# A change to a kernel

A Trainium2 kernel in Tile for eight cores. Each change is traced through the code before it is run; then its result is given, and at the end why.

## The inputs

From the reference program:

~~~python
D_MODEL = 1024
BATCH = 1
SEQ = 1024
DEPTH = 1
PLE_DIM = 256
CONV_HEADS = 8
CONV_HEAD_DIM = 64
CONV_WIDTH = CONV_HEADS * CONV_HEAD_DIM
CONV_K = 3
MLA_HEADS = 8
Q_LORA = 256
KV_LORA = 128
QK_NOPE = 64
QK_ROPE = 32
V_HEAD = 64
MLA_WIDTH = MLA_HEADS * V_HEAD
D_MIX = CONV_WIDTH + MLA_WIDTH
D_IN = 3 * CONV_WIDTH + Q_LORA + KV_LORA + QK_ROPE
D_FF = 2816
FFN_CONV_K = 3
Q_BLOCK = 128
ROPE_THETA = 10000.0
EPS = 1e-6
kernel_name = "hybrid_shortconv_mla_convffn_ple"
_first_inputs = setup_float32
_narrow_inputs = setup_float32
~~~

The reference program's inputs, by name, type and shape, before any split over the cores:

~~~text
x: bfloat16 [1, 1024, 1024]
p: bfloat16 [1, 1, 1024, 256]
norm_mix_g: bfloat16 [1, 1024]
w_in: bfloat16 [1, 1024, 1952]
conv_w: bfloat16 [1, 3, 512]
q_norm_g: bfloat16 [1, 256]
w_uq: bfloat16 [1, 256, 768]
kv_norm_g: bfloat16 [1, 128]
w_ukv: bfloat16 [1, 128, 1024]
w_o: bfloat16 [1, 1024, 1024]
norm_ffn_g: bfloat16 [1, 1024]
w_up: bfloat16 [1, 1024, 5632]
ffn_conv_w: bfloat16 [1, 3, 5632]
ffn_conv_b: bfloat16 [1, 5632]
w_down: bfloat16 [1, 2816, 1024]
ple_norm_g: bfloat16 [1, 1024]
w_ple_gate: bfloat16 [1, 1024, 1024]
w_ple_proj: bfloat16 [1, 256, 1024]
final_norm_g: bfloat16 [1024]
~~~

## The kernel

This version passes the check below.

~~~python
import ml_dtypes
import numpy as np
import concourse.bass as bass
import concourse.tile as tile
from concourse import mybir
from concourse.libnrt import CoreAddress, get_dma_mask_from_physical, logical_to_physical_core_id
BF = mybir.dt.bfloat16
F32 = mybir.dt.float32
ALU = mybir.AluOpType
ACTF = mybir.ActivationFunctionType
AX = mybir.AxisListType
G8 = [list(range(8))]
D = 1024
T = 128
NH = 8
EPS = 1e-6
DFF = 2816
FS = DFF // 8
CT = [(0, 128), (128, 128), (256, 96)]
def input_shard_spec():
    sh = ("core_a", "core_b", "hbm")
    return {"p": (None, None, sh, None)}
def kernel(tc, ins, outs):
    nc = tc.nc
    out = outs[0]
    pid = nc.partition_id()
    E = mybir.EngineType
    pos = np.arange(1024, dtype=np.float32)
    inv = (10000.0 ** (-np.arange(0, 32, 2, dtype=np.float32) / 32)).astype(np.float32)
    ang = pos[:, None] * inv[None, :]
    cos, sin = np.cos(ang), np.sin(ang)
    tbl = np.concatenate([cos, cos, -sin, sin], axis=1).astype(np.float32)
    tbl_d = nc.inline_tensor(tbl, name="ropetbl")
    hm = np.ones((8, 128, 2), dtype=np.float32)
    hm[0, :, 0] = 0.0
    hm[7, :, 1] = 0.0
    hm_d = nc.inline_tensor(hm, name="halomask")
    id_d = nc.inline_tensor(np.eye(128).astype(ml_dtypes.bfloat16), name="identb")
    x, p = ins["x"], ins["p"]
    w_in = ins["w_in"][0].rearrange("(kt k) n -> k kt n", k=128)
    from contextlib import ExitStack
    with ExitStack() as es:
        cst = es.enter_context(tc.sbuf_pool(name="cst", bufs=1))
        wts = es.enter_context(tc.sbuf_pool(name="wts", bufs=1))
        act = es.enter_context(tc.sbuf_pool(name="act", bufs=1))
        def after(i, j):
            tc.add_manual_dep(i.ins, j.ins.name, mybir.DependencyInfo(mybir.DependencyClass.Sync, mybir.DependencyReason.DATA),
                              reason="keep the DMA engines free for the exchange")
        nc.scalar.preload_act_table(ACTF.Exp)
        ident = cst.tile([128, 128], BF, name="ident")
        nc.scalar.dma_start(out=ident[:], in_=id_d[:, :])
        rows = cst.tile([8, 128], BF, name="rows")
        nc.scalar.dma_start(out=rows[0:8, :], in_=ins["norm_mix_g"][0].rearrange("(a b) -> a b", b=128))
        XH = act.tile([2, D], BF, name="XH", tag="fct", bufs=4)
        nc.scalar.dma_start(out=XH[0:1, :], in_=x[0, bass.ds((pid * T + 1023) % 1024, 1), :])
        nc.scalar.dma_start(out=XH[1:2, :], in_=x[0, bass.ds((pid * T + 128) % 1024, 1), :])
        wlat = wts.tile([128, 8, 416], BF, name="wlat")
        nc.sync.dma_start(out=wlat[:, 0:4, :], in_=w_in[:, 0:4, 1536:1952])
        X = act.tile([128, D], BF, name="X")
        nc.sync.dma_start(out=X[:], in_=x[0, bass.ds(pid * T, T), :])
        nc.sync.dma_start(out=wlat[:, 4:8, :], in_=w_in[:, 4:8, 1536:1952])
        wukv = wts.tile([128, 1024], BF, name="wukv")
        nc.sync.dma_start(out=wukv[:], in_=ins["w_ukv"][0])
        rows1 = cst.tile([16, 128], BF, name="rows1")
        nc.sync.dma_start(out=rows1[0:1, :], in_=ins["kv_norm_g"][0].rearrange("(a b) -> a b", b=128))
        tb = cst.tile([128, 64], F32, name="tb")
        nc.sync.dma_start(out=tb[:], in_=tbl_d[bass.ds(pid * T, T), :])
        nc.sync.dma_start(out=rows1[1:3, :], in_=ins["q_norm_g"][0].rearrange("(a b) -> a b", b=128))
        nc.sync.dma_start(out=rows1[3:15, :], in_=ins["conv_w"][0].rearrange("k (j b) -> (k j) b", b=128))
        hmk = cst.tile([128, 2], F32, name="hmk")
        nc.sync.dma_start(out=hmk[:], in_=hm_d[bass.ds(pid, 1), :, :].rearrange("o a b -> (o a) b"))
        wuq = wts.tile([128, 2, 768], BF, name="wuq")
        nc.sync.dma_start(out=wuq[:], in_=ins["w_uq"][0].rearrange("(kt k) n -> k kt n", k=128))
        late = []
        def big(nm):
            return wts.tile([128, 2048], BF, tag="big", bufs=16, name=nm)
        rows2 = cst.tile([16, 128], BF, name="rows2")
        frow = cst.tile([8, FS], BF, name="frow")
        P_t = act.tile([128, 256], BF, name="P_t")
        smalls = [(rows2[off:off + 8, :], src[0].rearrange("(a b) -> a b", b=128))
                  for off, src in ((0, ins["norm_ffn_g"]), (8, ins["ple_norm_g"]))]
        for gu in range(2):
            smalls.append((frow[gu * 4:gu * 4 + 3, :], ins["ffn_conv_w"][0][:, bass.ds(pid * FS + gu * DFF, FS)]))
            smalls.append((frow[gu * 4 + 3:gu * 4 + 4, :], ins["ffn_conv_b"][0:1, bass.ds(pid * FS + gu * DFF, FS)]))
        smalls.append((P_t[:], p[0, 0]))
        def small():
            if smalls:
                o, i_ = smalls.pop(0)
                late.append(nc.sync.dma_start(out=o, in_=i_))
        wcv = []
        for jh in range(2):
            vs = [None] * 3
            for i in (0, 2, 1):
                v = big(f"wcv{jh}{i}")[:].rearrange("k (kt n) -> k kt n", kt=8)
                dm = nc.sync.dma_start(out=v, in_=w_in[:, :, i * 512 + jh * 256:i * 512 + (jh + 1) * 256])
                vs[i] = v
                if jh == 1 or i == 1:
                    late.append(dm)
                    if jh == 1:
                        small()
            wcv.append(vs)
        wo = []
        w_o = ins["w_o"][0].rearrange("(kt k) n -> k kt n", k=128)
        wo = [None] * 8
        for i in (0, 2, 1, 3):
            v = big(f"wo{i}")[:].rearrange("k (kt n) -> k kt n", kt=2)
            late.append(nc.sync.dma_start(out=v, in_=w_o[:, i * 2:(i + 1) * 2, :]))
            small()
            wo[2 * i:2 * i + 2] = [v[:, 0, :], v[:, 1, :]]
        wup = wts.tile([128, 2, 8, FS], BF, name="wup")
        w_up = ins["w_up"][0].rearrange("(kt k) n -> k kt n", k=128)
        for gu in range(2):
            late.append(nc.sync.dma_start(out=wup[:, gu], in_=w_up[:, :, bass.ds(pid * FS + gu * DFF, FS)]))
        wpp = wts.tile([128, 2, D], BF, name="wpp")
        late.append(nc.sync.dma_start(out=wpp[:], in_=ins["w_ple_proj"][0].rearrange("(kt k) n -> k kt n", k=128)))
        wd = []
        w_down = ins["w_down"][0].rearrange("(r c) n -> c r n", r=8)
        late2, late3, late4, late5 = [], [], [], []
        for i, (c0, cn) in enumerate(CT):
            hs = []
            for j in range(4):
                if i == 2 and j == 3:
                    break
                v = big(f"wd{i}{j}")[:].rearrange("k (r n) -> k r n", r=2)
                dms = [nc.sync.dma_start(out=v[0:cn], in_=w_down[c0:c0 + cn, j * 2:(j + 1) * 2, :])]
                if i == 2:
                    dms.append(nc.sync.dma_start(out=v[96:128], in_=w_down[c0 + 32 * j:c0 + 32 * j + 32, 6:8, :]))
                (late2 if i < 2 else late3).extend(dms)
                hs += [v[:, 0, :], v[:, 1, :]]
            wd.append(hs)
        wg = []
        w_gt = ins["w_ple_gate"][0].rearrange("(kt k) n -> k kt n", k=128)
        for i in range(4):
            v = big(f"wg{i}")[:].rearrange("k (kt n) -> k kt n", kt=2)
            (late4 if i < 2 else late5).append(nc.sync.dma_start(out=v, in_=w_gt[:, i * 2:(i + 1) * 2, :]))
            wg += [v[:, 0, :], v[:, 1, :]]
        gfin = wts.tile([128, D], BF, name="gfin")
        late5.append(nc.sync.dma_start(out=gfin[:], in_=ins["final_norm_g"].rearrange("(o n) -> o n", o=1).broadcast_to([128, D])))
        mhalf = cst.tile([128, 2], F32, name="mhalf")
        nc.gpsimd.memset(mhalf[:], -0.5)
        def rstd_of(ms, n=128, nm="", add=None):
            r = act.tile([n, 1], F32, name="rstd" + nm)
            if add is not None:
                me = act.tile([n, 1], F32, name="mse" + nm)
                nc.gpsimd.tensor_scalar(out=me[:], in0=ms, scalar1=add, scalar2=None, op0=ALU.add)
                ms = me[:]
            nc.gpsimd.tensor_tensor(out=r[:], in0=ms, in1=mhalf[0:n, 0:1], op=ALU.pow)
            return r
        junk = act.tile([128, D], BF, name="junk")
        KH = [(0, 2), (2, 4), (4, 8)]
        kTh = [act.tile([98, 8, b - a, T], BF, name=f"kT{a}") for a, b in KH]
        kOf = [(i, h - a) for i, (a, b) in enumerate(KH) for h in range(a, b)]
        vA = act.tile([128, 8, 520], BF, name="vA")
        qT = act.tile([98, 8, T], BF, name="qT")
        yT = act.tile([128, 8, T], BF, name="yT")
        x2 = act.tile([128, D], F32, name="x2")
        wtmp = cst.tile([128, 1], F32, name="wtmp")
        pj = act.tile([128, D], F32, name="pj")
        ALL = {E.PE, E.DVE, E.Activation}
        SC = 96.0 ** -0.5
        zz = act.tile([128, 512], BF, name="zz", tag="pt", bufs=4)
        nc.gpsimd.memset(zz[:], 0.0)
        ones = act.tile([128, 128], F32, name="ones")
        nc.gpsimd.memset(ones[:], 1.0)
        kO = act.tile([98, 8, T], BF, name="kO")
        nc.gpsimd.memset(kO[96:98, :, :], 1.0)
        vO = act.tile([128, 8, 65], BF, name="vO")
        nc.gpsimd.memset(vO[:, :, 64:65], 1.0)
        kvs = ExitStack()
        cc = kvs.enter_context(tc.collective(replica_groups=G8, shared_outs=[k[:] for k in kTh] + [vA[:]], sems=4))
        wu8 = wukv[:].rearrange("l (h c) -> l h c", h=8)
        wq8 = wuq[:].rearrange("l k (h c) -> l k h c", h=8)
        with tc.psum_pool(name="ps1", bufs=1) as ps, tc.manual_schedule(engines=ALL | {E.Pool}):
            def tpose(dst, src, n=128):
                nc.tensor.transpose(dst, src, ident[0:n, 0:n])
            gv = cst.tile([128, 40], F32, name="gv")
            fcw = cst.tile([128, 3, 8], F32, name="fcw")
            vp = ps.tile([128, 40], BF, name="vp", tag="tp", bufs=2)
            lp = ps.tile([128, 512], F32, name="mm", bufs=5)
            cv0 = ps.tile([128, 3, 130], F32, name="cv")
            def spin(n, w=390):
                for _ in range(n):
                    nc.tensor.matmul(cv0[:].rearrange("a b c -> a (b c)")[:, 0:w], zz[:, 0:128], zz[:, 0:w], start=True, stop=True)
            spin(8)
            tpose(vp[:, 0:8], rows[0:8, :], 8)
            hT = act.tile([128, 8, 128], BF, name="hT")
            hTn = act.tile([128, 8, 130], BF, name="hTn")
            hpA = ps.tile([128, 5, 128], BF, name="tp", bufs=2)
            hpB = ps.tile([128, 3, 128], BF, name="tp", bufs=2)
            ms = act.tile([128, 2], F32, name="ms")
            nc.vector.tensor_tensor_reduce(out=junk[:, 0:512], in0=X[:, 0:512], in1=X[:, 0:512], scale=1.0 / D, scalar=EPS,
                                           op0=ALU.mult, op1=ALU.add, accum_out=ms[:, 0:1])
            nc.scalar.activation(junk[:, 512:1024], X[:, 512:1024], ACTF.Square, scale=float(D) ** -0.5, accum_out=ms[:, 1:2])
            nc.scalar.copy(gv[:, 0:8], vp[:, 0:8])
            msx = act.tile([128, 1], F32, name="msx")
            nc.gpsimd.tensor_tensor(out=msx[:], in0=ms[:, 0:1], in1=ms[:, 1:2], op=ALU.add)
            rs = rstd_of(msx[:], nm="x")
            for kt in range(8):
                tpose((hpA[:, kt, :] if kt < 5 else hpB[:, kt - 5, :]), X[:, kt * 128:(kt + 1) * 128])
            for a, b in ((0, 3), (3, 5)):
                nc.vector.tensor_tensor(out=hT[:, a:b, :], in0=hpA[:, a:b, :],
                                        in1=gv[:, a:b].unsqueeze(2).broadcast_to([128, b - a, 128]), op=ALU.mult)
            for kt in range(5, 8):
                nc.scalar.activation(hT[:, kt, :], hpB[:, kt - 5, :], ACTF.Copy, scale=gv[:, kt:kt + 1])
            def rstd_lat(m, nm):
                me = act.tile([128, 1], F32, name="mse" + nm)
                nc.gpsimd.tensor_scalar(out=me[:], in0=msx[:], scalar1=EPS, scalar2=m, op0=ALU.mult, op1=ALU.add)
                return rstd_of(me[:], nm=nm)
            spin(2)
            for kt in range(8):
                nc.tensor.matmul(lp[:, 256:416], hT[:, kt, :], wlat[:, kt, 256:416], start=kt == 0, stop=kt == 7)
            dgx = act.tile([128, 128], F32, name="dgx")
            nc.scalar.activation(dgx[:], ident[:], ACTF.Copy, scale=rs[:])
            rbp = ps.tile([128, 128], F32, name="mm", bufs=5)
            nc.tensor.matmul(rbp[:], ones[:], dgx[:], start=True, stop=True)
            rb = act.tile([128, 128], F32, name="rb")
            lq = ps.tile([128, 512], F32, name="mm", bufs=5)
            for kt in range(8):
                nc.tensor.matmul(lq[:, 0:256], hT[:, kt, :], wlat[:, kt, 0:256], start=kt == 0, stop=kt == 7)
            mk = act.tile([128, 1], F32, name="mk")
            nc.scalar.activation(junk[:, 0:128], lp[:, 256:384], ACTF.Square, scale=128.0 ** -0.5, accum_out=mk[:])
            rk = rstd_lat(mk[:], "k")
            nc.scalar.copy(rb[:], rbp[:])
            mq = act.tile([128, 1], F32, name="mq")
            nc.scalar.activation(junk[:, 128:384], lq[:, 0:256], ACTF.Square, scale=1.0 / 16, accum_out=mq[:])
            rq = rstd_lat(mq[:], "q")
            vp = ps.tile([128, 40], BF, name="vp", tag="tp", bufs=2)
            tpose(vp[:, 0:15], rows1[0:15, :], 15)
            nc.scalar.copy(gv[:, 8:23], vp[:, 0:15])
            hhp = ps.tile([128, 8, 2], BF, name="hhp", tag="tp", bufs=2)
            for kt in range(8):
                tpose(hhp[:, kt, :], XH[:, kt * 128:(kt + 1) * 128], 2)
            tbr = cst.tile([128, 64], F32, name="tbr")
            nc.vector.tensor_scalar(out=tbr[:], in0=tb[:], scalar1=rs[:], scalar2=None, op0=ALU.mult)
            def rope(dst, src, h, nm, tb=tb):
                t1 = act.tile([128, h, 32], F32, name="rt1" + nm, tag="fct" if h == 8 else "rt1", bufs=4 if h == 8 else 1)
                t2 = act.tile([128, h, 32], F32, name="rt2" + nm, tag="fct" if h == 8 else "rt2", bufs=4 if h == 8 else 1)
                nc.vector.tensor_tensor(out=t1[:], in0=src, in1=tb[:, 0:32].unsqueeze(1).broadcast_to([128, h, 32]), op=ALU.mult)
                nc.vector.tensor_tensor(out=t2[:, :, 0:16], in0=src[:, :, 16:32],
                                        in1=tb[:, 32:48].unsqueeze(1).broadcast_to([128, h, 16]), op=ALU.mult)
                nc.vector.tensor_tensor(out=t2[:, :, 16:32], in0=src[:, :, 0:16],
                                        in1=tb[:, 48:64].unsqueeze(1).broadcast_to([128, h, 16]), op=ALU.mult)
                nc.vector.tensor_tensor(out=dst, in0=t1[:], in1=t2[:], op=ALU.add)
            krt = act.tile([128, 1, 32], BF, name="krt")
            rope(krt[:], lp[:, 384:416].rearrange("a (h b) -> a h b", h=1), 1, "k", tbr)
            spin(2)
            def hTn_(eng, a, b):
                eng.tensor_tensor(out=hTn[:, a:b, 1:129], in0=hT[:, a:b, :],
                                  in1=rb[:].unsqueeze(1).broadcast_to([128, b - a, 128]), op=ALU.mult)
            hTn_(nc.vector, 0, 3)
            cN = act.tile([128, 128], BF, name="cN")
            nc.vector.tensor_scalar(out=cN[:], in0=lp[:, 256:384], scalar1=rk[:], scalar2=None, op0=ALU.mult)
            hsq = act.tile([128, 8, 2], F32, name="hsq")
            hht = act.tile([128, 8, 2], F32, name="hht")
            nc.vector.tensor_copy(hht[:], hhp[:])
            nc.vector.tensor_tensor(out=hsq[:], in0=hht[:], in1=hht[:], op=ALU.mult)
            nc.vector.tensor_tensor(out=hht[:], in0=hht[:], in1=gv[:, 0:8].unsqueeze(2).broadcast_to([128, 8, 2]), op=ALU.mult)
            cp = ps.tile([128, 128], BF, name="tp", bufs=2)
            tpose(cp[:], cN[:])
            ssp = ps.tile([128, 8, 2], F32, name="ssp", tag="tp", bufs=2)
            nc.tensor.matmul(ssp[:], ones[:], hsq[:], start=True, stop=True)
            hTn_(nc.vector, 3, 5)
            qN = act.tile([128, 256], BF, name="qN")
            nc.vector.tensor_scalar(out=qN[:], in0=lq[:, 0:256], scalar1=rq[:], scalar2=None, op0=ALU.mult)
            msh = act.tile([128, 2], F32, name="msh")
            nc.vector.tensor_reduce(out=msh[:], in_=ssp[:].rearrange("p k h -> p h k"), axis=AX.X, op=ALU.add)
            hTn_(nc.gpsimd, 5, 8)
            rh = act.tile([128, 2], F32, name="rh")
            nc.gpsimd.tensor_scalar(out=rh[:], in0=msh[:], scalar1=1.0 / D, scalar2=EPS, op0=ALU.mult, op1=ALU.add)
            nc.gpsimd.tensor_tensor(out=rh[:], in0=rh[:], in1=mhalf[:], op=ALU.pow)
            nc.gpsimd.tensor_tensor(out=rh[:], in0=rh[:], in1=hmk[:], op=ALU.mult)
            def conv_mm(j, i, dst):
                for kt in range(8):
                    nc.tensor.matmul(dst, wcv[j // 2][i][:, kt, (j % 2) * 128:(j % 2 + 1) * 128], hTn[:, kt, :], start=kt == 0, stop=kt == 7)
            xss = {}
            def conv_sb(j, ct, a=0, b=3):
                if a == 0:
                    xss[j] = act.tile([128, 3, 130], F32, name="xs", bufs=2)
                nc.scalar.copy(xss[j][:, a:b, :], ct)
            def conv_ops(j):
                xs = xss[j]
                u = act.tile([128, 130], F32, name="u", bufs=2)
                t = act.tile([128, 128], F32, name="cvt", bufs=2)
                t2 = [act.tile([128, 128], F32, name="cvt2", bufs=2) for _ in range(2)]
                def tap(k, dst):
                    return lambda: nc.gpsimd.tensor_scalar(out=dst[:], in0=u[:, k:k + 128], scalar1=gv[:, 11 + 4 * k + j:12 + 4 * k + j],
                                                           scalar2=None, op0=ALU.mult)
                def add(k):
                    return lambda: nc.gpsimd.tensor_tensor(out=t[:], in0=t[:], in1=t2[k][:], op=ALU.add)
                return [lambda: nc.gpsimd.tensor_tensor(out=u[:], in0=xs[:, 0, :], in1=xs[:, 1, :], op=ALU.mult),
                        tap(0, t), tap(1, t2[0]), tap(2, t2[1]), add(0), add(1),
                        lambda: nc.gpsimd.tensor_tensor(out=yT[:, j, :], in0=xs[:, 2, 1:129], in1=t[:], op=ALU.mult)]
            def conv_dve(j):
                xs = xss[j]
                u = act.tile([128, 130], F32, name="u", bufs=2)
                nc.vector.tensor_tensor(out=u[:], in0=xs[:, 0, :], in1=xs[:, 1, :], op=ALU.mult)
                t = act.tile([128, 128], F32, name="cvt", bufs=2)
                nc.vector.tensor_scalar(out=t[:], in0=u[:, 0:128], scalar1=gv[:, 11 + j:12 + j], scalar2=None, op0=ALU.mult)
                for k in (1, 2):
                    nc.vector.scalar_tensor_tensor(out=t[:], in0=u[:, k:k + 128], scalar=gv[:, 11 + 4 * k + j:12 + 4 * k + j], in1=t[:],
                                                   op0=ALU.mult, op1=ALU.add)
                nc.vector.tensor_tensor(out=yT[:, j, :], in0=xs[:, 2, 1:129], in1=t[:], op=ALU.mult)
            def ksend(i):
                a, b = KH[i]
                return cc.remote_dma_broadcast_einops(
                    kTh[i][:].rearrange("d r h t -> d r (h t)"), kO[:, a:b, :].rearrange("d h t -> d (h t)"),
                    remote_sem=cc.sems[i], repeat="R p f -> S p R f")
            kps = []
            for h0, h1 in ((0, 2), (2, 4)):
                kp = ps.tile([96, h1 - h0, 128], F32, name="mm", bufs=5)
                nc.tensor.matmul(kp[64:96], krt[:, 0, :], ident[:].unsqueeze(1).broadcast_to([128, h1 - h0, 128]), start=True, stop=True)
                kps.append(kp)
            cT = act.tile([128, 128], BF, name="cT")
            nc.scalar.activation(cT[:], cp[:], ACTF.Copy, scale=gv[:, 8:9])
            for i, h0 in enumerate((0, 2)):
                for h in (h0, h0 + 1):
                    nc.tensor.matmul(kps[i][0:64, h - h0, :], wu8[:, h, 0:64], cT[:], start=True, stop=True)
            qp = ps.tile([128, 2, 128], BF, name="tp", bufs=2)
            qnT = act.tile([128, 2, 128], BF, name="qnT")
            for k in range(2):
                tpose(qp[:, k, :], qN[:, k * 128:(k + 1) * 128])
            nc.vector.tensor_tensor(out=qnT[:], in0=qp[:], in1=gv[:, 9:11].unsqueeze(2).broadcast_to([128, 2, 128]), op=ALU.mult)
            spin(3)
            nc.scalar.copy(kO[0:96, 0:2, :], kps[0][:])
            inc = [ksend(0)]
            nc.scalar.copy(kO[0:96, 2:4, :], kps[1][:])
            inc.append(ksend(1))
            nc.vector.tensor_tensor(out=hTn[:, :, 0:130:129], in0=hht[:], in1=rh[:].unsqueeze(1).broadcast_to([128, 8, 2]), op=ALU.mult)
            rp = ps.tile([128, 8, 32], F32, name="mm", bufs=5)
            for k in range(2):
                nc.tensor.matmul(rp[:], qnT[:, k, :], wq8[:, k, :, 64:96], start=k == 0, stop=k == 1)
            cv0 = ps.tile([128, 3, 130], F32, name="cv")
            conv_mm(0, 0, cv0[:, 0, :])
            k4 = ps.tile([96, 4, 128], F32, name="mm", bufs=5)
            nc.tensor.matmul(k4[64:96], krt[:, 0, :], ident[:].unsqueeze(1).broadcast_to([128, 4, 128]), start=True, stop=True)
            for h in range(4, 8):
                nc.tensor.matmul(k4[0:64, h - 4, :], wu8[:, h, 0:64], cT[:], start=True, stop=True)
            nc.scalar.copy(kO[0:96, 4:8, :], k4[:])
            inc.append(ksend(2))
            trig = cc.last_trigger
            qrt = act.tile([128, 8, 32], BF, name="qrt")
            rope(qrt[:], rp[:], 8, "q")
            qps = [ps.tile([96, 2, 128], F32, name="mm", bufs=5) for _ in range(4)]
            for h in range(8):
                for k in range(2):
                    nc.tensor.matmul(qps[h // 2][0:64, h % 2, :], wq8[:, k, h, 0:64], qnT[:, k, :], start=k == 0, stop=k == 1)
            for h in range(8):
                nc.tensor.matmul(qps[h // 2][64:96, h % 2, :], qrt[:, h, :], ident[:], start=True, stop=True)
            for i in range(4):
                (nc.vector.tensor_copy if i % 2 == 0 else nc.scalar.copy)(qT[0:96, 2 * i:2 * i + 2, :], qps[i][:])
            conv_mm(0, 2, cv0[:, 1, :])
            vp2 = ps.tile([128, 512], F32, name="mm", bufs=5)
            nc.tensor.matmul(vp2[:], cT[:], wu8[:, :, 64:128], start=True, stop=True)
            nc.scalar.copy(vO[:, :, 0:64], vp2[:].rearrange("t (h c) -> t h c", h=8))
            conv_sb(0, cv0[:, 0:2, :], 0, 2)
            with kvs:
                incv = cc.remote_dma_broadcast_einops(vA[:], vO[:].rearrange("t h c -> t (h c)"),
                                                      remote_sem=cc.sems[3], repeat="R p f -> S p R f")
                for dm in late:
                    after(dm, trig)
                for i, n, dst in ((0, inc[0], kTh[0][:]), (1, inc[1], kTh[1][:]), (2, inc[2], kTh[2][:]), (3, incv, vA[:])):
                    cc.wait_inc(cc.sems[i], n, acquire=[dst])
        yM = act.tile([128, 8, 64], BF, name="yM")
        x1 = act.tile([128, D], F32, name="x1")
        x1b = act.tile([128, D], BF, name="H")
        m1 = act.tile([128, 4], F32, name="m1")
        hfO = act.tile([128, 8, T], BF, name="hfO")
        hfT = act.tile([128, 64 * T], BF, name="hfT")
        HC = [(0, 1), (1, 2), (2, 4), (4, 6), (6, 8)]
        hfA = [hfT[:, a * 8 * T:b * 8 * T].rearrange("p (r k t) -> p r k t", r=8, k=b - a) for a, b in HC]
        hfk = [hfA[i][:, :, kt - a, :] for i, (a, b) in enumerate(HC) for kt in range(a, b)]
        hfs = ExitStack()
        with tc.psum_pool(name="ps2", bufs=1, reuse_waits="tile") as ps, tc.manual_schedule(engines=ALL | {E.Pool}):
            nms, s1t, m3s, pts, os_ = {}, {}, {}, {}, {}
            def S(i):
                h, n = i // 2, i % 2
                s1 = s1t[i] = ps.tile([128, 512], F32, name="s1", bufs=3)
                nc.tensor.matmul(s1[:], qT[0:96, h, :], kTh[kOf[h][0]][0:96, n * 4:(n + 1) * 4, kOf[h][1], :], start=True, stop=True)
            def R(i):
                b, c = i // 4, i % 4
                if c == 0:
                    nms[b] = act.tile([128, 2, 2], F32, name="nm", bufs=2)
                nc.vector.tensor_reduce(out=nms[b][:, c // 2, c % 2:c % 2 + 1], in_=s1t[i][:], axis=AX.X, op=ALU.max, negate=True)
            def M(b):
                m3 = m3s[b] = act.tile([128, 2, 2], BF, name="m3", bufs=2)
                mm = act.tile([128, 2], F32, name="mmn", bufs=2)
                for e in range(2):
                    nc.gpsimd.tensor_scalar(out=mm[:, e:e + 1], in0=nms[b][:, e, 0:1], scalar1=nms[b][:, e, 1:2], scalar2=None, op0=ALU.min)
                nc.gpsimd.tensor_copy(m3[:, :, 0], mm[:])
                nc.gpsimd.tensor_tensor(out=m3[:, :, 1], in0=mm[:], in1=m3[:, :, 0], op=ALU.subtract)
            def mp_(b):
                mp = ps.tile([2, 2, 128], BF, name="mp", bufs=1)
                for i in range(2):
                    nc.tensor.transpose(mp[:, i, :], m3s[b][:, i, :], ident[:])
                nc.scalar.copy(qT[96:98, b * 2:b * 2 + 2, :], mp[:])
            def s2_(h, n):
                s2 = ps.tile([128, 4, 128], F32, name="s2", bufs=2)
                for r in range(4):
                    nc.tensor.matmul(s2[:, r, :], kTh[kOf[h][0]][:, n * 4 + r, kOf[h][1], :], qT[:, h, :], start=True, stop=True)
                pt = pts[h, n] = act.tile([128, 4, 128], BF, name="pt", bufs=4)
                nc.scalar.activation(pt[:], s2[:], ACTF.Exp, scale=SC)
            def o_(h, n):
                b, i = h // 2, h % 2
                if i == 0 and n == 0:
                    os_[b] = ps.tile([128, 2, 65], F32, name="o", bufs=1)
                for r in range(4):
                    nc.tensor.matmul(os_[b][:, i, :], pts[h, n][:, r, :], vA[:, n * 4 + r, h * 65:(h + 1) * 65],
                                     start=n == 0 and r == 0, stop=n == 1 and r == 3)
            def N(b):
                o = os_[b]
                rz = act.tile([128, 2], F32, name="rz", bufs=2)
                nc.vector.reciprocal(rz[:], o[:, :, 64])
                nc.vector.tensor_tensor(out=yM[:, b * 2:b * 2 + 2, :], in0=o[:, :, 0:64],
                                        in1=rz[:].unsqueeze(2).broadcast_to([128, 2, 64]), op=ALU.mult)
            def y_(b):
                yp = ps.tile([128, 128], BF, name="yp", tag="mp", bufs=1)
                nc.tensor.transpose(yp[:], yM[:, 2 * b:2 * b + 2, :].rearrange("a b c -> a (b c)"), ident[:])
                nc.scalar.copy(yT[:, 4 + b, :], yp[:])
            def rows_T():
                vp = ps.tile([128, 40], BF, name="vp", tag="mp", bufs=1)
                nc.tensor.transpose(vp[:, 0:16], rows2[:], ident[0:16, 0:16])
                for i, (c0, cn) in enumerate(CT):
                    nc.tensor.transpose(vp[0:cn, 16 + i * 8:24 + i * 8], frow[:, c0:c0 + cn], ident[0:8, 0:8])
                nc.scalar.copy(gv[:, 24:40], vp[:, 0:16])
                fl = fcw[:].rearrange("p i k -> p (i k)")
                nc.scalar.copy(fl[:, 0:16], vp[:, 16:32])
                nc.scalar.copy(fl[0:96, 16:24], vp[0:96, 32:40])
            op = []
            hx = slice(0, 512), slice(512, 768), slice(768, 1024)
            def x_():
                for n in range(3):
                    op.append(ps.tile([128, 512], F32, name="s1", bufs=3)[:, 0:hx[n].stop - hx[n].start])
                    if n > 0:
                        nc.tensor.matmul(op[n], ident[:], X[:, hx[n]], start=True, stop=False)
            def w_(kt, last=False, ns=(0, 1, 2)):
                for n in ns:
                    nc.tensor.matmul(op[n], yT[:, kt, :], wo[kt][:, hx[n]], start=n == 0 and kt == 0, stop=last)
            cvt = {}
            def cv_(j, c, t=None, k=None):
                t = j if t is None else t
                k = c if k is None else k
                if k == 0:
                    cvt[t] = ps.tile([128, 3, 130], F32, name="cv", bufs=1)
                conv_mm(j, (0, 2, 1)[c], cvt[t][:, k, :])
            pq = []
            hfc = []
            def pump(n):
                for f in pq[:n]:
                    f()
                del pq[:n]
            def SR(i):
                S(i)
                if i % 4 == 3 and i > 8:
                    N(i // 4 - 2)
                R(i)
                if i % 4 == 3:
                    M(i // 4)
                    if i == 7:
                        hfc.append(hfs.enter_context(tc.collective(replica_groups=G8, shared_outs=[hfT[:]], sems=5)))
                    pump(4)
            for i in range(7):
                SR(i)
                if i in (2, 4):
                    cv_(1, i // 2 - 1)
            conv_sb(1, cvt[1][:, 0:2, :], 0, 2)
            for b in range(2):
                h = 2 * b
                mp_(b)
                if b > 0:
                    cv_(0, 2, "b", 0)
                    o_(h - 1, 0)
                    o_(h - 1, 1)
                SR(4 * b + 7)
                s2_(h, 0)
                SR(4 * b + 8)
                s2_(h, 1)
                SR(4 * b + 9)
                s2_(h + 1, 0)
                o_(h, 0)
                if b > 0:
                    y_(b - 1)
                SR(4 * b + 10)
                s2_(h + 1, 1)
                o_(h, 1)
            cv_(1, 2, "b", 1)
            mp_(2)
            for j in range(2):
                conv_sb(j, cvt["b"][:, j:j + 1, :], 2, 3)
            pq += conv_ops(0)
            o_(3, 0)
            o_(3, 1)
            SR(15)
            pump(7)
            s2_(4, 0)
            s2_(4, 1)
            cv_(2, 0)
            s2_(5, 0)
            o_(4, 0)
            y_(1)
            s2_(5, 1)
            o_(4, 1)
            cv_(2, 1)
            mp_(3)
            pq += conv_ops(1)
            pump(7)
            x_()
            o_(5, 0)
            s2_(6, 0)
            o_(5, 1)
            N(2)
            s2_(6, 1)
            cv_(2, 2)
            conv_sb(2, cvt[2][:])
            conv_dve(2)
            s2_(7, 0)
            o_(6, 0)
            y_(2)
            s2_(7, 1)
            o_(6, 1)
            w_(0)
            cv_(3, 0)
            o_(7, 0)
            cv_(3, 1)
            cv_(3, 2)
            o_(7, 1)
            N(3)
            conv_sb(3, cvt[3][:])
            conv_dve(3)
            rows_T()
            nc.scalar.activation(wtmp[:], pts[7, 1][:, 0, 0:1], ACTF.Silu)
            for kt in (1, 4, 5, 2):
                w_(kt)
            y_(3)
            for n in range(3):
                for kt in (6, 3, 7):
                    w_(kt, last=kt == 7, ns=(n,))
            ms1 = act.tile([128, 1], F32, name="msf")
            nc.vector.tensor_tensor(out=x1[:, hx[0]], in0=op[0], in1=X[:, hx[0]], op=ALU.add)
            for n in range(3):
                nc.scalar.activation(junk[:, hx[n]], x1[:, hx[0]] if n == 0 else op[n], ACTF.Square, scale=float(D) ** -0.5, accum_out=m1[:, n:n + 1])
            nc.vector.tensor_copy(x1b[:, hx[1]], op[1])
            nc.vector.tensor_scalar(out=m1[:, 3:4], in0=m1[:, 0:1], scalar1=m1[:, 1:2], scalar2=EPS, op0=ALU.add, op1=ALU.add)
            nc.vector.tensor_tensor(out=ms1[:], in0=m1[:, 3:4], in1=m1[:, 2:3], op=ALU.add)
            r1 = rstd_of(ms1[:], nm="f")
            nc.scalar.copy(x1b[:, hx[0]], x1[:, hx[0]])
            nc.vector.tensor_copy(x1b[:, hx[2]], op[2])
            dg = act.tile([128, 128], BF, name="dg")
            nc.vector.tensor_scalar(out=dg[:], in0=ident[:], scalar1=r1[:], scalar2=None, op0=ALU.mult)
            for n in (1, 2):
                nc.scalar.copy(x1[:, hx[n]], op[n])
        with tc.psum_pool(name="ps3", bufs=1, reuse_waits="tile") as ps:
            spt = ps.tile([128, 256], F32, name="spin")
            pjp = [ps.tile([128, 512], F32, name="pj", bufs=2) for _ in range(2)]
            with hfs:
                cc = hfc[0]
                incs = []
                def send(c):
                    incs.append(cc.remote_dma_broadcast_einops(
                        hfA[c].rearrange("p r a t -> p r (a t)"), hfO[:, HC[c][0]:HC[c][1], :].rearrange("p a t -> p (a t)"),
                        remote_sem=cc.sems[c], repeat="R p f -> S p R f"))
                    if c == 3:
                        for dm in late2:
                            after(dm, cc.last_trigger)
                wsp = wup[:, 0].rearrange("k a n -> k (a n)")
                with tc.manual_schedule(engines={E.PE, E.DVE, E.Activation}):
                    for _ in range(5):
                        nc.tensor.matmul(spt[:], wsp[:, 0:128], wsp[:, 0:256], start=True, stop=True)
                    for c, (a, b) in enumerate(HC):
                        hp = ps.tile([128, 2, 128], F32, name="tp", bufs=4)
                        for kt in range(a, b):
                            nc.tensor.matmul(hp[:, kt - a, :], x1b[:, kt * 128:(kt + 1) * 128], dg[:], start=True, stop=True)
                        if c in (1, 3):
                            for kt in range(a, b):
                                nc.scalar.activation(hfO[:, kt, :], hp[:, kt - a, :], ACTF.Copy, scale=gv[:, 24 + kt:25 + kt])
                        else:
                            nc.vector.tensor_tensor(out=hfO[:, a:b, :], in0=hp[:, 0:b - a, :],
                                                    in1=gv[:, 24 + a:24 + b].unsqueeze(2).broadcast_to([128, b - a, 128]), op=ALU.mult)
                        send(c)
                with tc.manual_schedule(engines={E.PE, E.DVE, E.Activation}):
                    pT = act.tile([128, 2, 128], BF, name="pT")
                    pp = ps.tile([128, 2, 128], BF, name="pp")
                    for k in range(2):
                        nc.tensor.transpose(pp[:, k, :], P_t[:, k * 128:(k + 1) * 128], ident[:])
                    nc.scalar.copy(pT[:], pp[:])
                    for _ in range(3):
                        nc.tensor.matmul(spt[:], wsp[:, 0:128], wsp[:, 0:256], start=True, stop=True)
                    for n in range(2):
                        for k in range(2):
                            nc.tensor.matmul(pjp[n][:], pT[:, k, :], wpp[:, k, n * 512:(n + 1) * 512], start=k == 0, stop=k == 1)
                    for _ in range(9):
                        nc.tensor.matmul(spt[:], wsp[:, 0:128], wsp[:, 0:256], start=True, stop=True)
                    for n in range(2):
                        nc.scalar.copy(pj[:, n * 512:(n + 1) * 512], pjp[n][:])
                for c in range(len(HC)):
                    cc.wait_inc(cc.sems[c], incs[c], acquire=[hfA[c]])
        sT = act.tile([128, 3, 8, T], BF, name="sT", tag="vA")
        sA = [sT[0:CT[i][1], i] for i in range(3)]
        with tc.collective(replica_groups=G8, shared_outs=[sT[:]], sems=3) as cc:
          with tc.psum_pool(name="ps4", bufs=1, reuse_waits="tile") as ps:
            incs = []
            for i, (c0, cn) in enumerate(CT):
                ab = []
                for gu in range(2):
                    ab.append(ps.tile([128, 8, 128], F32, name="up", bufs=4)[0:cn])
                seq = [(kt, gu) for kt in range(8) for gu in range(2)] if i == 0 else [(kt, gu) for gu in (1, 0) for kt in range(8)]
                for kt, gu in seq:
                    for n in range(2):
                        nc.tensor.matmul(ab[gu][:, n * 4:(n + 1) * 4, :], wup[:, gu, kt, c0:c0 + cn],
                                         hfk[kt][:, n * 4:(n + 1) * 4, :], start=kt == 0, stop=kt == 7)
                ts = {}
                for gu in (1, 0):
                    a = ab[gu][:].rearrange("c r t -> c (r t)")
                    w = [fcw[0:cn, i, gu * 4 + k:gu * 4 + k + 1] for k in range(4)]
                    t = act.tile([128, D], F32, name="fct", bufs=4)[0:cn]
                    nc.scalar.activation(t[:], a, ACTF.Identity, bias=w[3], scale=w[1])
                    nc.vector.scalar_tensor_tensor(out=t[:, 1:D], in0=a[:, 0:D - 1], scalar=w[0], in1=t[:, 1:D], op0=ALU.mult, op1=ALU.add)
                    nc.vector.scalar_tensor_tensor(out=t[:, 0:D - 1], in0=a[:, 1:D], scalar=w[2], in1=t[:, 0:D - 1], op0=ALU.mult, op1=ALU.add)
                    ts[gu] = t
                sg = ts[0]
                nc.scalar.activation(sg[:], ts[0][:], ACTF.Silu)
                if i == 2:
                    nc.scalar.activation(wtmp[0:cn], sg[:, 0:1], ACTF.Sigmoid)
                sO = act.tile([128, D], BF, name="sO", bufs=2)[0:cn]
                nc.vector.tensor_tensor(out=sO[:], in0=sg[:], in1=ts[1][:], op=ALU.mult)
                incs.append(cc.remote_dma_broadcast_einops(sA[i], sO[:].rearrange("c (r t) -> c r t", r=8),
                                                           remote_sem=cc.sems[i], rearrange="R P S F -> S P R F"))
                for dm in (late3, late4, late5)[i]:
                    after(dm, cc.last_trigger)
          for i in range(3):
            cc.wait_inc(cc.sems[i], incs[i], acquire=[sA[i]])
        for j, cp in enumerate((nc.vector.tensor_copy, nc.scalar.copy, nc.gpsimd.tensor_copy)):
            cp(sT[96:128, 2, 2 * j:2 * j + 2, :], sT[32 * j:32 * j + 32, 2, 6:8, :])
        x2b = act.tile([128, D], BF, name="H")
        ppT = act.tile([128, 8, T], BF, name="ppT")
        with tc.psum_pool(name="ps5", bufs=1, reuse_waits="tile") as ps, \
                tc.manual_schedule(engines={E.PE, E.DVE, E.Activation}):
            cols = [slice(0, 320), slice(320, 640), slice(640, 896), slice(896, 1024)]
            dcol = [slice(0, 512), slice(512, 768), slice(768, 1024)]
            gps = [ps.tile([128, 512], F32, name=f"gp{q}")[:, 0:cols[q].stop - cols[q].start] for q in range(2)]
            hp = [ps.tile([128, 2, 256], F32, name="tp", bufs=2)]
            hp.append(ps.tile([128, 2, 256], F32, name="tp", bufs=2))
            dn = [ps.tile([128, 512], F32, name=f"dn{n}")[:, 0:dcol[n].stop - dcol[n].start] for n in range(3)]
            gps.append(ps.tile([128, 512], F32, name="gp2")[:, 0:256])
            m2 = act.tile([128, 4], F32, name="m2")
            def dn_(i, n):
                for r in range(len(wd[i])):
                    nc.tensor.matmul(dn[n], sT[:, i, r, :], wd[i][r][:, dcol[n]],
                                     start=(i == 0 and r == 0), stop=(i == 2 and r == 5))
            def x2_(n):
                nc.vector.tensor_tensor(out=x2b[:, dcol[n]], in0=dn[n], in1=x1[:, dcol[n]], op=ALU.add)
            def sq2(n):
                nc.scalar.activation(junk[:, dcol[n]], x2b[:, dcol[n]], ACTF.Square, scale=float(D) ** -0.5, accum_out=m2[:, n:n + 1])
            def x2f(n):
                nc.vector.tensor_tensor(out=x2[:, dcol[n]], in0=dn[n], in1=x1[:, dcol[n]], op=ALU.add)
            def t2_(c):
                if c >= 2:
                    hp.append(ps.tile([128, 2, 256], F32, name="tp", bufs=2))
                for i in range(2):
                    nc.tensor.matmul(hp[c][:, i, 0:128], x2b[:, (2 * c + i) * 128:(2 * c + i + 1) * 128], ident[:], start=True, stop=True)
            def ev(c):
                if c % 2 == 0:
                    for i in range(2):
                        kt = 2 * c + i
                        nc.scalar.activation(ppT[:, kt, :], hp[c][:, i, 0:128], ACTF.Copy, scale=gv[:, 32 + kt:33 + kt])
                else:
                    nc.vector.tensor_tensor(out=ppT[:, 2 * c:2 * c + 2, :], in0=hp[c][:, :, 0:128],
                                            in1=gv[:, 32 + 2 * c:34 + 2 * c].unsqueeze(2).broadcast_to([128, 2, 128]), op=ALU.mult)
            def gate(q, k0, k1):
                for kt in range(k0, k1):
                    nc.tensor.matmul(gps[q], ppT[:, kt, :], wg[kt][:, cols[q]], start=kt == 0, stop=kt == 7)
            for i, n in ((0, 0), (0, 1), (1, 0), (1, 1), (0, 2), (1, 2), (2, 0), (2, 1)):
                dn_(i, n)
            x2_(0)
            t2_(0)
            t2_(1)
            ev(0)
            x2_(1)
            ev(1)
            x2f(1)
            sq2(0)
            dn_(2, 2)
            t2_(2)
            ev(2)
            x2_(2)
            x2f(2)
            gate(0, 0, 4)
            t2_(3)
            ev(3)
            sq2(2)
            sq2(1)
            gate(1, 0, 4)
            nc.vector.tensor_scalar(out=m2[:, 3:4], in0=m2[:, 0:1], scalar1=m2[:, 2:3], scalar2=EPS, op0=ALU.add, op1=ALU.add)
            ms2 = act.tile([128, 1], F32, name="msp")
            nc.vector.tensor_tensor(out=ms2[:], in0=m2[:, 3:4], in1=m2[:, 1:2], op=ALU.add)
            r2 = rstd_of(ms2[:], nm="p")
            x2f(0)
            gate(0, 4, 8)
            gate(1, 4, 8)
            gate(2, 0, 8)
            gps.append(ps.tile([128, 512], F32, name="dn0")[:, 0:128])
            gate(3, 0, 8)
            x3 = x1
            xg = x2
            m4 = act.tile([128, 4], F32, name="m4")
            m5 = act.tile([128, 2], F32, name="m5")
            gts = {}
            def sg_(q):
                gts[q] = act.tile([128, 512], F32, name="gt", tag="fct", bufs=4)[:, 0:cols[q].stop - cols[q].start]
                nc.scalar.activation(gts[q], gps[q], ACTF.Sigmoid, scale=r2[:])
            def mu_(q):
                nc.vector.tensor_tensor(out=gts[q], in0=gts[q], in1=pj[:, cols[q]], op=ALU.mult)
            def ad_(q):
                nc.vector.tensor_tensor(out=x3[:, cols[q]], in0=gts[q], in1=x2[:, cols[q]], op=ALU.add)
            def sq(q):
                nc.scalar.activation(junk[:, cols[q]], x3[:, cols[q]], ACTF.Square, scale=float(D) ** -0.5, accum_out=m4[:, q:q + 1])
            def fin(q):
                (nc.gpsimd if q < 2 else nc.vector).tensor_tensor(out=xg[:, cols[q]], in0=x3[:, cols[q]], in1=gfin[:, cols[q]], op=ALU.mult)
            for q in range(4):
                sg_(q)
                mu_(q)
                if q == 0:
                    nc.gpsimd.tensor_tensor(out=x3[:, cols[0]], in0=gts[0], in1=x2[:, cols[0]], op=ALU.add)
                    fin(0)
                elif q == 1:
                    ad_(1)
                    fin(1)
            ad_(2)
            ad_(3)
            for q in range(4):
                sq(q)
            nc.vector.tensor_scalar(out=m5[:, 0:1], in0=m4[:, 0:1], scalar1=m4[:, 1:2], scalar2=EPS, op0=ALU.add, op1=ALU.add)
            fin(2)
            nc.vector.tensor_scalar(out=m5[:, 1:2], in0=m4[:, 2:3], scalar1=m4[:, 3:4], scalar2=m5[:, 0:1], op0=ALU.add, op1=ALU.add)
            rz = rstd_of(m5[:, 1:2], nm="z")
            fin(3)
            oO = act.tile([128, D], BF, name="oO")
            nc.vector.tensor_scalar(out=oO[:, 0:640], in0=xg[:, 0:640], scalar1=rz[:], scalar2=None, op0=ALU.mult)
            nc.scalar.activation(oO[:, 640:1024], xg[:, 640:1024], ACTF.Copy, scale=rz[:])
        with ExitStack():
            oA = act.tile([128, 8, D], BF, name="oA", tag="hfT")
            rows_of = out[0].rearrange("(r t) n -> t r n", r=8)
            with tc.collective(replica_groups=G8, shared_outs=[oA[:]], sems=7) as cc:
                def route(arm, src, dst):
                    base = arm.logical - arm.logical % 8
                    a, b = (logical_to_physical_core_id(base + r, arm.node_id_4) for r in (src, dst))
                    return CoreAddress.from_physical(b), get_dma_mask_from_physical(a, b)
                for arm in tc.SwitchCoreId([E.Pool, E.SP], n=128):
                    rank = arm.logical % 8
                    if rank == 0:
                        cc.wait_entry_barrier(synchronizes=[])
                        nc.sync.dma_start(out=rows_of[:, 0, :], in_=oO[:])
                        for g, (r0, r1) in enumerate(((1, 2), (2, 3), (3, 4), (4, 5), (5, 6), (6, 7), (7, 8))):
                            total = sum(bin(route(arm, r, 0)[1]).count("1") for r in range(r0, r1))
                            cc.wait_inc(cc.sems[g], total, acquire=[oA[:, r0:r1, :]])
                            nc.sync.dma_start(out=rows_of[:, r0:r1, :], in_=oA[:, r0:r1, :])
                    else:
                        dst, mask = route(arm, rank, 0)
                        cc.remote_dma(oA[:, rank, :], oO[:], remote_sem=cc.sems[rank - 1], pid=dst.pnc,
                                      routing_id=dst.rid, dma_engine_mask=mask)
~~~

## The check

Each version is built for the chip and then run in the instruction-level simulator with its race detector on. The run must end, and the outputs must be finite and agree with the reference within bounds. A version can fail by a data race, a semaphore race, a deadlock, NaN or inf, wrong values, a read of memory that it has not written, or a refusal by the build. The simulator fills memory that was never written with NaN and refuses most reads of bytes that still belong to an earlier tile. Tile gives a tile its slot at its first write; tiles of one tag take their slots in the order in which the code first writes them, while other ready work may be reordered; a deadlock over slots is found when the kernel is built. The race detector takes semaphore waits and drains, with what follows from them, as order. Queue order serves between TensorE's matmuls and transposes, except in the row-tile case below; on another engine it does not order a compute instruction's write after an earlier compute instruction's read, whatever the distance. It also counts as data races, when nothing orders them, two engines on one PSUM bank and 32-partition quadrant, reads included; two matmuls from different row tiles of one tiling mode into one bank and quadrant; and two Pool instructions in which different Q7 cores both read or both write the same 16 partitions, the cores being counted from each operand's start partition. A wait on an engine's compute instruction covers its earlier compute instructions. Most reads of SBUF or PSUM bytes last written under another tensor's name are refused, padding included.

## Change 1, to the kernel above

~~~diff
--- before.py
+++ after.py
@@ -325,12 +325,9 @@
             inc = [ksend(0)]
             nc.scalar.copy(kO[0:96, 2:4, :], kps[1][:])
             inc.append(ksend(1))
-            nc.vector.tensor_tensor(out=hTn[:, :, 0:130:129], in0=hht[:], in1=rh[:].unsqueeze(1).broadcast_to([128, 8, 2]), op=ALU.mult)
             rp = ps.tile([128, 8, 32], F32, name="mm", bufs=5)
             for k in range(2):
                 nc.tensor.matmul(rp[:], qnT[:, k, :], wq8[:, k, :, 64:96], start=k == 0, stop=k == 1)
-            cv0 = ps.tile([128, 3, 130], F32, name="cv")
-            conv_mm(0, 0, cv0[:, 0, :])
             k4 = ps.tile([96, 4, 128], F32, name="mm", bufs=5)
             nc.tensor.matmul(k4[64:96], krt[:, 0, :], ident[:].unsqueeze(1).broadcast_to([128, 4, 128]), start=True, stop=True)
             for h in range(4, 8):
@@ -348,9 +345,12 @@
                 nc.tensor.matmul(qps[h // 2][64:96, h % 2, :], qrt[:, h, :], ident[:], start=True, stop=True)
             for i in range(4):
                 (nc.vector.tensor_copy if i % 2 == 0 else nc.scalar.copy)(qT[0:96, 2 * i:2 * i + 2, :], qps[i][:])
-            conv_mm(0, 2, cv0[:, 1, :])
             vp2 = ps.tile([128, 512], F32, name="mm", bufs=5)
             nc.tensor.matmul(vp2[:], cT[:], wu8[:, :, 64:128], start=True, stop=True)
+            nc.vector.tensor_tensor(out=hTn[:, :, 0:130:129], in0=hht[:], in1=rh[:].unsqueeze(1).broadcast_to([128, 8, 2]), op=ALU.mult)
+            cv0 = ps.tile([128, 3, 130], F32, name="cv")
+            conv_mm(0, 0, cv0[:, 0, :])
+            conv_mm(0, 2, cv0[:, 1, :])
             nc.scalar.copy(vO[:, :, 0:64], vp2[:].rearrange("t (h c) -> t h c", h=8))
             conv_sb(0, cv0[:, 0:2, :], 0, 2)
             with kvs:
@@ -430,11 +430,10 @@
             def x_():
                 for n in range(3):
                     op.append(ps.tile([128, 512], F32, name="s1", bufs=3)[:, 0:hx[n].stop - hx[n].start])
-                    if n > 0:
-                        nc.tensor.matmul(op[n], ident[:], X[:, hx[n]], start=True, stop=False)
+                    nc.tensor.matmul(op[n], ident[:], X[:, hx[n]], start=True, stop=False)
             def w_(kt, last=False, ns=(0, 1, 2)):
                 for n in ns:
-                    nc.tensor.matmul(op[n], yT[:, kt, :], wo[kt][:, hx[n]], start=n == 0 and kt == 0, stop=last)
+                    nc.tensor.matmul(op[n], yT[:, kt, :], wo[kt][:, hx[n]], start=False, stop=last)
             cvt = {}
             def cv_(j, c, t=None, k=None):
                 t = j if t is None else t
@@ -460,8 +459,8 @@
                     pump(4)
             for i in range(7):
                 SR(i)
-                if i in (2, 4):
-                    cv_(1, i // 2 - 1)
+                if i in (4, 6):
+                    cv_(1, i // 2 - 2)
             conv_sb(1, cvt[1][:, 0:2, :], 0, 2)
             for b in range(2):
                 h = 2 * b
@@ -501,8 +500,7 @@
             o_(4, 1)
             cv_(2, 1)
             mp_(3)
-            pq += conv_ops(1)
-            pump(7)
+            conv_dve(1)
             x_()
             o_(5, 0)
             s2_(6, 0)
@@ -535,22 +533,26 @@
                 for kt in (6, 3, 7):
                     w_(kt, last=kt == 7, ns=(n,))
             ms1 = act.tile([128, 1], F32, name="msf")
-            nc.vector.tensor_tensor(out=x1[:, hx[0]], in0=op[0], in1=X[:, hx[0]], op=ALU.add)
-            for n in range(3):
-                nc.scalar.activation(junk[:, hx[n]], x1[:, hx[0]] if n == 0 else op[n], ACTF.Square, scale=float(D) ** -0.5, accum_out=m1[:, n:n + 1])
-            nc.vector.tensor_copy(x1b[:, hx[1]], op[1])
-            nc.vector.tensor_scalar(out=m1[:, 3:4], in0=m1[:, 0:1], scalar1=m1[:, 1:2], scalar2=EPS, op0=ALU.add, op1=ALU.add)
-            nc.vector.tensor_tensor(out=ms1[:], in0=m1[:, 3:4], in1=m1[:, 2:3], op=ALU.add)
+            def sq1(n):
+                nc.scalar.activation(junk[:, hx[n]], op[n], ACTF.Square, scale=float(D) ** -0.5, accum_out=m1[:, n:n + 1])
+            sq1(0)
+            sq1(1)
+            sqj = act.tile([128, 256], F32, name="gt", tag="fct", bufs=4)
+            nc.vector.tensor_tensor_reduce(out=sqj[:], in0=op[2], in1=op[2], scale=1.0 / D, scalar=EPS,
+                                           op0=ALU.mult, op1=ALU.add, accum_out=m1[:, 2:3])
+            nc.vector.tensor_scalar(out=ms1[:], in0=m1[:, 0:1], scalar1=m1[:, 1:2], scalar2=m1[:, 2:3], op0=ALU.add, op1=ALU.add)
             r1 = rstd_of(ms1[:], nm="f")
-            nc.scalar.copy(x1b[:, hx[0]], x1[:, hx[0]])
-            nc.vector.tensor_copy(x1b[:, hx[2]], op[2])
+            nc.scalar.copy(x1b[:, hx[0]], op[0])
+            for n in (1, 2):
+                nc.vector.tensor_copy(x1b[:, hx[n]], op[n])
             dg = act.tile([128, 128], BF, name="dg")
             nc.vector.tensor_scalar(out=dg[:], in0=ident[:], scalar1=r1[:], scalar2=None, op0=ALU.mult)
-            for n in (1, 2):
+            for n in range(3):
                 nc.scalar.copy(x1[:, hx[n]], op[n])
         with tc.psum_pool(name="ps3", bufs=1, reuse_waits="tile") as ps:
+            pjp = [ps.tile([128, 512], F32, name="pj", bufs=2) for _ in range(2)]
+            pp = ps.tile([128, 2, 128], BF, name="pp")
             spt = ps.tile([128, 256], F32, name="spin")
-            pjp = [ps.tile([128, 512], F32, name="pj", bufs=2) for _ in range(2)]
             with hfs:
                 cc = hfc[0]
                 incs = []
@@ -578,7 +580,6 @@
                         send(c)
                 with tc.manual_schedule(engines={E.PE, E.DVE, E.Activation}):
                     pT = act.tile([128, 2, 128], BF, name="pT")
-                    pp = ps.tile([128, 2, 128], BF, name="pp")
                     for k in range(2):
                         nc.tensor.transpose(pp[:, k, :], P_t[:, k * 128:(k + 1) * 128], ident[:])
                     nc.scalar.copy(pT[:], pp[:])
~~~

### Trace

1. The hunks, in order.
 - ps1: the `hTn[:, :, 0:130:129]` edge write, the tile `cv0` (tag `cv`, one slot) and `conv_mm(0, 0, ...)` move behind the `qT` copies and `vp2`. `conv_mm(0, 2, ...)` follows them.
 - `x_`/`w_`: `op[0]` also gets an identity matmul with `start=True`; every `w_` matmul has `start=False`.
 - The SR loop: `cv_(1, 0)` and `cv_(1, 1)` move from i = 2, 4 to i = 4, 6.
 - `conv_ops(1)` plus `pump(7)` become `conv_dve(1)`: tags `u`, `cvt`, `xs`, and `yT[:, 1, :]`.
 - The norm tail: squares of `op[0]` and `op[1]` on ScalarE, the square of `op[2]` on VectorE into `sqj` (tag `fct`); new forms for `ms1`, `x1b` and `x1`.
 - ps3: the `tile()` calls of `pjp`, `pp` and `spt` change order.

2. ps1, slots. Is the `mm` rotation disturbed? The five slots take lp, rbp, lq, kps[0], kps[1]. Then rp takes rbp's slot, k4 lp's, and the qps tiles and vp2 likely those of lq, kps, rp and k4. The `mm` tiles keep their order, and `cv0` is not among them. lp is last read by `cN` and `krt`, rp by `rope(qrt...)`, and k4 by the `kO[0:96, 4:8, :]` copy; all of these precede the reuse. The order of the `mm` tiles is unchanged.

3. ps1, data and engine order. Does the late edge write leave a `conv_mm` reading unwritten columns? `conv_mm` reads `hTn[:, kt, :]`, columns 0 to 129. Columns 1 to 128 come from the three `hTn_` calls; columns 0 and 129 come from the moved write, which still stands before both `conv_mm` calls. Its inputs `hht` and `rh` were finished earlier on VectorE and Pool. On VectorE it now follows `rope` and two `qT` copies. Those wait on qps matmuls, which stand before `conv_mm` on TensorE, so no cycle forms. `spin(3)` runs before `cv0` is rebound and so writes the old tile. The last read of `cv0` is `conv_sb(0, cv0[:, 0:2, :], 0, 2)`, after both groups. The second group's `first_mm` clears only bits, and the first group is already complete. This hunk closes.

4. `x_` and `w_`. Are the accumulation flags right? For n = 0, 1, 2 the first matmul into `op[n]` is now `ident.T @ X` with `start=True`. Each `s1` tile is 512 fp32, 2 KiB, one bank, so no two groups share a zero region. `w_(0)` adds with `start=False`, and the last add is kt = 7 with `stop=True`. `op[0]` thus holds X plus the projection, which the old VectorE add supplied. The `s1` slots are free once R(13), R(14) and R(15) have read their tiles, all before `x_()`. The values agree.

5. The SR loop. i = 4 gives c = 0, i = 6 gives c = 1. c = 0 creates `cvt[1]` and fills `[:, 0, :]` with component 0; c = 1 fills `[:, 1, :]` with component 2. `conv_sb(1, cvt[1][:, 0:2, :], 0, 2)` comes after i = 6. The next `cv` tile, "b", is first written at b = 1, after that read is issued. The weights `wcv[0][0]` and `wcv[0][2]` are the same as before. This closes.

6. `conv_dve(1)`. Has anything in `pq` lost its pump? `conv_ops(0)` adds 7 closures; SR(15) runs 4 and `pump(7)` runs the other 3, so `pq` is empty. `xss[1]` has components 0 and 1 from the early copy and component 2 from `conv_sb(j, cvt["b"]...)`. That copy stands on ScalarE before the exponentials of `s2_(4, ...)`, so VectorE can proceed. `u` and `cvt` take their second slots; `conv_dve(2)` takes slots of `conv_ops(0)` or `conv_dve(1)` once their last readers are done. `conv_sb(2)` and `conv_sb(3)` reuse the slots of `xss[0]` and `xss[1]`, whose readers are `conv_ops(0)` on Pool and `conv_dve(1)` on VectorE. `gv` columns 12, 16 and 20 were written in ps1. `w_(1)` reads `yT[:, 1, :]` later. No cycle and no missing writer.

7. The tail, sums and slots. `sqj` is the fourth `fct` tile after XH, rt1q and rt2q; it uses 1 KiB of the 4 KiB slot. ms1 = m1[0] + m1[1] + m1[2], with EPS as the reduction's initial value and 1/D as its scale. Both scalars of the `tensor_scalar` are fp32 [128, 1]. The sum is right provided the third term is a real sum of squares.

8. The tail, operand legality. The new line reads `in0=op[2], in1=op[2]`, and `op` holds slices of `ps.tile`, so both tensor inputs are in PSUM. Is that allowed on VectorE? The Trainium skill's PSUM page says that a VectorE instruction may take at most one tensor input from PSUM; given two, the second is read as zeros without an error. The exceptions there are pointer scalars and MATCH pairs, neither of which is this. Both operands naming the same tensor is not listed as an exception.

9. Do the older lines ever do this? The ps1 reduction squares X, in SBUF. The halo path first runs `nc.vector.tensor_copy(hht[:], hhp[:])` and only then squares `hht`. `x2_` pairs `dn[n]` with `x1`, `N` pairs `o` with `rz`, and the convolution taps pair `a` with `t`. Each takes one PSUM tensor, so the new line is the only one with two.

10. What follows from it? If the operand check stands in the build, the kernel is refused before any run. If not, and zeros are read, m1[2] is only EPS, the mean square loses the share of 256 of 1024 columns, and r1 is about 15 percent too large, since 1/sqrt(0.75) = 1.155. That scales every input to the FFN and gives wrong values. The printed lines do not show which place checks the rule, nor whether the simulator models the zeros.

11. Remaining tail accesses. ScalarE reads `op[0]` and `op[1]`; VectorE copies `op[1]` and `op[2]`; ScalarE then copies all three to `x1`. Tile serializes pairs of engines in one bank of a tensor, and the queues hold no opposite order. `x1b` is fully written (512 + 256 + 256), and `x1` as well.

12. ps3. The banks are pj 2, pp 1, spin 1, tp 4, which is 8 in both orders. Slots come at first write, and the first writes keep their order: spin, tp, pp, pj. Waits on ps2 tiles end at reads issued before ps3, so no cycle appears.

13. Weighing. Everything but the two-PSUM reduction closes. That operand pair is on every schedule. A refusal by the build is met first; wrong values come next if the rule is only modelled in the run. A pass would need both build and simulator to ignore the rule. The forecast is a refusal over the operands of `tensor_tensor_reduce`.

Verdict before the run: the build refuses it (chance of passing: 23 in 100).

### Result

The version was refused by the build.

~~~text
AssertionError: custom_op TENSOR_TENSOR_REDUCE: in0 and in1 are both PSUM; copy one to SBUF first
~~~

## Trying a fix

Step 8 found this fault: the message's `in0` and `in1` are the two `op[2]` operands of the `sqj` reduction. The repair copies `op[2]` into `x1` on VectorE and squares that fp32 copy there, so ScalarE's third `x1` copy is dropped.

~~~diff
--- before.py
+++ after.py
@@ -539,5 +539,6 @@
             sq1(1)
             sqj = act.tile([128, 256], F32, name="gt", tag="fct", bufs=4)
-            nc.vector.tensor_tensor_reduce(out=sqj[:], in0=op[2], in1=op[2], scale=1.0 / D, scalar=EPS,
+            nc.vector.tensor_copy(x1[:, hx[2]], op[2])
+            nc.vector.tensor_tensor_reduce(out=sqj[:], in0=x1[:, hx[2]], in1=x1[:, hx[2]], scale=1.0 / D, scalar=EPS,
                                            op0=ALU.mult, op1=ALU.add, accum_out=m1[:, 2:3])
             nc.vector.tensor_scalar(out=ms1[:], in0=m1[:, 0:1], scalar1=m1[:, 1:2], scalar2=m1[:, 2:3], op0=ALU.add, op1=ALU.add)
@@ -548,5 +549,5 @@
             dg = act.tile([128, 128], BF, name="dg")
             nc.vector.tensor_scalar(out=dg[:], in0=ident[:], scalar1=r1[:], scalar2=None, op0=ALU.mult)
-            for n in range(3):
+            for n in range(2):
                 nc.scalar.copy(x1[:, hx[n]], op[n])
         with tc.psum_pool(name="ps3", bufs=1, reuse_waits="tile") as ps:
~~~

Both inputs now lie in SBUF, as in the ps1 reduction over `X`. `x1` keeps all 1024 columns: 256 from VectorE and 768 from ScalarE, and the square uses the same fp32 values. No tile or bank is added. The remaining risk is a fault elsewhere in the change that the refusal hid, such as the new order of the ps3 tiles or the moved edge write; both traced clean, so a pass is likely. Chance of passing: 87 in 100.

The patched version passed the check.

The run confirms that the reduction no longer has two PSUM inputs and that the rest of the change passes with it; the patched version was not run on a chip. The patch cures the fault for the check and keeps the square on VectorE. It gives up ScalarE's `x1` copy of the last 256 columns, and the reduction now follows a VectorE copy. Calling `sq1(2)` on ScalarE would also remove the pair, but EPS enters `ms1` only through the reduction's `scalar=EPS`, so it would then have to be added in another place.

## Why change 1 failed

The deciding rule is one PSUM tensor input at most for a VectorE instruction. The Trainium skill's PSUM page states it, and the build enforces it here. Before the change, `nc.scalar.activation` took these sums with one tensor input each, and the kernel's only `tensor_tensor_reduce` read `X`, in SBUF.

On a chip. The build refuses this version, so no program exists and nothing reaches a chip.

The trace in hindsight. The forecast was right, and step 8 decided it. Step 9 holds on recount. Step 10 left open which place enforces the rule; the message settles that the build does. Its figure 1.155 assumes equal energy in all columns, and that branch was not run. The closures in steps 2 to 6 and 12 concern lines that the patched version keeps unchanged, and it passed. No second fault was named.

To carry over. When a change gives a VectorE instruction two tensor inputs, as a square or a product does, trace both to their pools: at most one may be in PSUM, and the same PSUM tile given twice counts as two.
